# A change to a kernel

A Trainium2 kernel in raw Bass. Each change is traced through the code before it is run; then its result is given, and at the end why.

## The inputs

From the reference program:

~~~python
D_MODEL = 1024
BATCH = 1
SEQ = 256
DEPTH = 2
N_MIXERS = 3
CHUNK = 64
D_FF = 2816
LN_EPS = 1e-5
NORM_EPS = 1e-6
DN_ALPHA = (2 * DEPTH) ** 0.25
DN_BETA = (8 * DEPTH) ** -0.25
GLA_HEADS = 4
GLA_DK = D_MODEL // (2 * GLA_HEADS)
GLA_DV = D_MODEL // GLA_HEADS
GLA_KEY = GLA_HEADS * GLA_DK
GLA_VAL = GLA_HEADS * GLA_DV
GLA_RANK = 16
GLA_TAU = 16.0
GLA_SPLITS = (GLA_KEY, GLA_KEY, GLA_VAL, GLA_VAL, GLA_RANK)
RET_HEADS = 4
RET_DK = D_MODEL // RET_HEADS
RET_DV = 2 * D_MODEL // RET_HEADS
RET_KEY = RET_HEADS * RET_DK
RET_VAL = RET_HEADS * RET_DV
RET_SPLITS = (RET_KEY, RET_KEY, RET_VAL, RET_VAL)
ROPE_BASE = 10000.0
SSD_INNER = 2 * D_MODEL
SSD_HEADDIM = 64
SSD_HEADS = SSD_INNER // SSD_HEADDIM
SSD_GROUPS = 4
SSD_HPG = SSD_HEADS // SSD_GROUPS
SSD_STATE = 128
SSD_CONV = 4
SSD_CONV_DIM = SSD_INNER + 2 * SSD_GROUPS * SSD_STATE
SSD_SPLITS = (SSD_INNER, SSD_CONV_DIM, SSD_HEADS)
N_LAYERS_A = len(range(0, DEPTH, N_MIXERS))
DEPTH_2 = 1
HEAD_DIM = 64
def setup_inputs(seed=0):
    out = dict(first_inputs(seed))
    for name, value in second_inputs(seed + 1).items():
        if name != "x":
            out[name + "_2"] = value
    return out
def setup_inputs(seed=0):
    import zlib
    import numpy as np
    out = dict(_drawn_inputs(seed))
    spreads = {}
    factors = {'gla_b_gate': 5.616,
     'gla_norm_g': 8.0,
     'ret_norm_g': 24.624,
     'b_forget_2': 64.0,
     'ln1_b_2': 2.925,
     'ln2_b_2': 2.869}
    for name, (base, spread) in spreads.items():
        noise = np.random.default_rng([zlib.crc32(name.encode()), seed]).standard_normal(out[name].shape)
        drawn = base * np.exp(spread * noise) if base else spread * noise
        out[name] = __import__('jax').numpy.asarray(drawn.astype(out[name].dtype))
    for name, factor in factors.items():
        out[name] = (out[name] * factor).astype(out[name].dtype)
    return out
~~~

## The kernel

This version passes the check below. Parts that the changes do not touch are left out, as marked.

~~~python
from contextlib import ExitStack
import concourse.bass as bass
import numpy as np
from concourse import mybir
F32 = mybir.dt.float32
F32R = mybir.dt.float32r
U32 = mybir.dt.uint32
ALU = mybir.AluOpType
ACT = mybir.ActivationFunctionType
AX_X = mybir.AxisListType.X
P = 128
D = 1024
TOK = 256
TB = TOK // P
KC = D // P
NCOL = 512
# ... lines 17 to 20 left out
GLA_HEADS, GLA_DK, GLA_DV, GLA_RANK, GLA_TAU = 4, 128, 256, 16, 16.0
# ... lines 22 to 35 left out
GLA_UNITS, RET_UNITS, SEC_UNITS = 6, 12, 11
N_FFN0 = 0
N_GLA = N_FFN0 + FFN_TILES
N_GLA_OUT = N_GLA + 2 * GLA_UNITS
# ... lines 40 to 50 left out
def build(nc, io):
    ctx = ExitStack()
    with ctx:
        def sb(name, shape, dt=F32, where=ctx):
            return where.enter_context(nc.sbuf_tensor(name, shape, dt))
        def sem(name):
            return ctx.enter_context(nc.semaphore(name))
# ... lines 58 to 60 left out
        x_hi = sb("operand_hi", [P, KC, TOK], F32R)
        x_lo = sb("operand_lo", [P, KC, TOK], F32R)
# ... lines 63 to 75 left out
        rstd = sb("rstd", [P, 8])
        minus_half = sb("minus_half", [P, 8])
        bank = ctx.enter_context(nc.psum_tensor("psum", [P, 8, NCOL], F32))
        acc = bank[:, 0:4, :]
# ... lines 80 to 87 left out
        with ExitStack() as ph:
            g_qT = sb("gla_qT", [P, GLA_HEADS, TOK], F32, ph)
            g_kT = sb("gla_kT", [P, GLA_HEADS, TOK], F32, ph)
            g_v = sb("gla_v", [P, TB, D], F32, ph)
            g_r = sb("gla_r", [P, TB, D], F32, ph)
# ... lines 93 to 160 left out
        pair_free = [sem("pair_free0"), sem("pair_free1")]
# ... lines 162 to 165 left out
        var_ready, rstd_ready = sem("var_ready"), sem("rstd_ready")
        xn_ready, resid_ready = sem("xn_ready"), sem("resid_ready")
        rows_loaded = sem("rows_loaded")
        turned, turned_hi, operand_ready = sem("turned"), sem("turned_hi"), sem("operand_ready")
# ... lines 170 to 180 left out
        ss_ready, gate_ready, mixed = sem("ss_ready"), sem("gate_ready"), sem("mixed")
# ... lines 182 to 198 left out
        pairs = [work[:, 0:2, :], work[:, 2:4, :]]
        quarter_pair = [pairs[0], pairs[0], pairs[1], pairs[0]]
        ret_hi = lambda c: r_hi2[:, c:c + 2, :] if c < KC else x_hi[:, c - KC:c - KC + 2, :]
        block_acc = lambda tb: acc[:, 2 * tb:2 * tb + 2, :]
        slot_of = lambda n: n % RING
        order = ["ln1", "gla", "ln2", "ln3", "ln4", "ret", "ln5", "ln6", "mrg", "ln7"]
        turns, at = {"x": 0}, KC // 2
        for what in order:
# ... lines 207 to 240 left out
        def _(pool):
            step = [0]
            def link(ins):
                step[0] += 1
                ins.then_inc(pool_step, 1)
                pool.wait_ge(pool_step, step[0])
            powers = [0]
            def inverse_root(out, var, scale, eps, n):
# ... lines 249 to 251 left out
                nc.gpsimd.tensor_tensor(out, out, minus_half[:, 0:n], ALU.pow).then_inc(rstd_ready, 1)
            link(nc.gpsimd.memset(minus_half[:, :], -0.5))
            def split_lo(n):
                s = slot_of(n)
                pool.wait_ge(hi_split, n + 1)
                pool.wait_ge(lo_split, n)
                nc.gpsimd.tensor_tensor(w_lo[:, s, :], raw[:, s, :], w_hi[:, s, :].bitcast(F32),
                                        ALU.subtract).then_inc(lo_split, 1)
# ... lines 260 to 263 left out
            def residual(tb, alpha):
                nc.gpsimd.tensor_scalar(resid[:, tb, :], xn[:, tb, :], alpha, 0.0, ALU.mult, ALU.add).then_inc(resid_ready, 1)
# ... lines 266 to 282 left out
            def gate_gain(tb, heads):
# ... lines 284 to 286 left out
                last.then_inc(gate_ready, 1)
# ... lines 288 to 298 left out
            for u in range(4):
                for j in range(2):
# ... lines 301 to 304 left out
                    nc.gpsimd.tensor_tensor(qk[:, 0, :], by_cos[:, 0, :], by_sin[:, 1, :], ALU.subtract)
                    nc.gpsimd.tensor_tensor(qk[:, 1, :], by_sin[:, 0, :], by_cos[:, 1, :], ALU.add).then_inc(rope_done, 1)
            pool.wait_ge(ret_loaded, 32)
            def head_gain(h):
                pool.wait_ge(unit_copied, 3 + h)
                for tb in range(TB):
                    cols = slice(h * RET_DV, (h + 1) * RET_DV)
                    last = nc.gpsimd.tensor_tensor(r_g[:, tb, cols], r_g[:, tb, cols], r_gain, ALU.mult)
                last.then_inc(gate_ready, 1)
            head_gain(0)
            inverse_root(rstd[:, 0:4], mv[:, 0:4, 1], 1.0, NORM_EPS, 4)
            head_gain(1)
            inverse_root(rstd[:, 4:8], mv[:, 4:8, 1], 1.0, NORM_EPS, 4)
# ... lines 318 to 321 left out
            for br in range(2):
                for g, (tb, heads) in enumerate(groups):
                    pool.wait_ge(weight_ready, 3 * br + g + 1)
                    for h in heads:
                        p = a_p[:, h, block_cols(tb)]
                        last = nc.gpsimd.tensor_scalar(p, p, a_sum[:, tb, h:h + 1], 0.0, ALU.mult, ALU.add)
# ... lines 328 to 331 left out
        def _(act):
            step = [0]
            def link(ins):
                step[0] += 1
                ins.then_inc(act_step, 1)
                act.wait_ge(act_step, step[0])
            def split_hi(n, i=0):
                if n >= N_TILES:
                    return
                s = slot_of(n)
                act.wait_ge(weight_loaded[s], i * 16 + 16 * (n // RING + 1))
                if n >= RING:
                    act.wait_ge(weights_used, i * RING + (n - RING + 1))
                nc.scalar.activation(w_hi[:, s, :], raw[:, s, :], ACT.Copy).then_inc(hi_split, 1)
            def turn_hi(what, hi, banks, swap=0):
                for b in banks:
# ... lines 348 to 359 stand in the diff
                    link(nc.scalar.activation(squares[:, :], xn[:, tb, :], ACT.Square, bias=scaled_mean[:, tb:tb + 1],
                                              scale=D ** -0.5, accum_out=variance[:, tb:tb + 1]))
                    act.sem_inc(var_ready, 1)
                    if ln == 8:
                        continue
                    if tb == 0:
                        split_hi(end + 1)
                    rows_hi(f"ln{ln}", tb, block_acc(tb))
                    if tb == 0:
                        split_hi(end + 2)
            def ffn(n0, f):
# ... lines 371 to 374 left out
                def hidden_hi(j, slot, src, i=0):
                    nc.scalar.activation(hid_hi[:, 2 * slot:2 * slot + 2, :], src, ACT.Copy).then_inc(hid_hi_done, 1)
# ... lines 377 to 394 left out
            def unit(n, u, out, func=ACT.Copy, scale=1.0):
# ... lines 396 to 398 left out
                ins = nc.scalar.activation(out, src, func, scale=scale)
                ins.then_inc(pair_free[u % 2], 1)
                split_hi(n + 4)
            act.dma_start(ident, io["constants"][:, 0, :]).then_inc(ident_loaded, 16)
            rows_hi("x", 0, block_acc(0))
            split_hi(0)
            split_hi(1)
            rows_hi("x", 1, block_acc(1))
            split_hi(2)
            ffn(N_FFN0, 0)
            for dst, name in ((g_tail, "gla_w_low"), (g_wg, "gla_w_gate"), (g_bg, "gla_b_gate"),
                              (g_cst, "gla_constants")):
                act.dma_start(dst[tuple([slice(None)] * len(dst.shape))], io[name]).then_inc(gla_loaded, 16)
            act.dma_start(g_gain[:, :], io["gla_gain"].to_broadcast([P, GLA_DV])).then_inc(gla_loaded, 16)
# ... lines 413 to 415 left out
            nc.scalar.activation(g_tail_hi[:, :, :], g_tail[:, :, :], ACT.Copy).then_inc(tail_hi_done, 1)
            unit(n, 0, g_v[:, :, 0:512])
            act.wait_ge(low_ready, 1)
            nc.scalar.activation(g_low[:, :], acc[0:GLA_RANK, 0, 0:TOK], ACT.Copy).then_inc(low_copied, 1)
            flat = lambda t: t.rearrange("p h t -> p (h t)")
            unit(n + 2, 1, g_v[:, :, 512:1024])
            act.wait_ge(naz_ready, 1)
            link(nc.scalar.activation(g_t[:, :, :], g_t[:, :, :], ACT.Exp))
            nc.scalar.activation(g_t[:, :, :], g_t[:, :, :], ACT.Ln, bias=1.0).then_inc(ln1p_ready, 1)
            unit(n + 4, 2, as_pair(g_qT[:, :, :]), scale=GLA_DK ** -0.5)
            act.wait_ge(cum_ready, 1)
            nc.scalar.activation(g_up[:, :, :], g_cum[:, :, :], ACT.Exp, scale=1.0 / GLA_TAU)
            nc.scalar.activation(g_dn[:, :, :], g_cum[:, :, :], ACT.Exp, scale=-1.0 / GLA_TAU)
            nc.scalar.activation(g_end[:, :, :], g_end[:, :, :], ACT.Exp, scale=1.0 / GLA_TAU).then_inc(exp_ready, 1)
            unit(n + 6, 3, as_pair(g_kT[:, :, :]))
            split_hi(n + 11)
            for tb in range(TB):
                act.wait_ge(kend_turned, tb + 1)
                nc.scalar.activation(g_kend[:, tb, :], acc[:, 3 * tb, :], ACT.Copy).then_inc(kend_copied, 1)
            def gate_copied(u):
                act.wait_ge(pair_free[u % 2], u // 2 + 1)
                act.sem_inc(unit_copied, 1)
            def square_sums(tb):
                act.wait_ge(gla_o, tb + 1)
                for h in range(GLA_HEADS):
                    src = acc[:, 2 * tb + h // 2, (h % 2) * GLA_DV:(h % 2 + 1) * GLA_DV]
                    link(nc.scalar.activation(g_junk[:, :], src, ACT.Square,
                                              accum_out=g_ss[:, 4 * tb + h:4 * tb + h + 1]))
                act.sem_inc(var_ready, 1)
            act.wait_ge(weights_used, n + 10)
            nc.scalar.activation(g_r[:, :, 0:512], pairs[0], ACT.Silu).then_inc(pair_free[0], 1)
            gate_copied(4)
            split_hi(n + 12)
            split_hi(n + 13)
            square_sums(0)
# ... lines 451 to 462 stand in the diff
            ffn(N_FFN2, 2)
            act.dma_start(r_cst[:, :], io["ret_constants"]).then_inc(ret_loaded, 16)
            layer_norm(4, N_RET)
            n = N_RET
            unit(n, 0, r_v[:, :, 0:512])
            for u in range(1, 5):
                n += 2
                split_hi(n + 3)
# ... lines 471 to 477 left out
            def quarter_hi(h):
                for b in range(2):
                    act.wait_ge(turned, turns["ret"] + 2 * h + b + 1)
                    nc.scalar.activation(ret_hi(4 * h + 2 * b).rearrange("p c t -> p (c t)"), quarter_pair[h][:, b, :],
                                         ACT.Copy).then_inc(turned_hi, 1)
            for u in range(8, 12):
# ... lines 484 to 487 left out
                nc.scalar.activation(r_g[:, :, (u - 8) * 512:(u - 7) * 512], pairs[u % 2], ACT.Silu).then_inc(pair_free[u % 2], 1)
                act.wait_ge(pair_free[u % 2], 3 + u // 2 + 1)
                act.sem_inc(unit_copied, 1)
# ... lines 491 to 504 left out
            def part(u, out, scale=1.0, mid=None):
                split_hi(n + 2 * u + 3)
                if mid:
                    mid()
                act.wait_ge(weights_used, n + 2 * u + 2)
                nc.scalar.activation(out, pairs[u % 2], ACT.Copy, scale=scale).then_inc(pair_free[u % 2], 1)
# ... lines 511 to 516 left out
            def copy_sums():
                act.wait_ge(cum_f, 1)
                nc.scalar.activation(a_c[:, :, :], acc[:, 1, 0:TB * HEADS].rearrange("p (t h) -> p t h", t=TB), ACT.Copy)
                nc.scalar.activation(a_cT[:, :], acc[0:HEADS, 0, 0:TOK], ACT.Copy, scale=-1.0).then_inc(cT_copied, 1)
# ... lines 521 to 527 left out
            def pt_copy(br, heads):
                for h in heads:
                    act.wait_ge(p_turned, 8 * br + h + 1)
                    nc.scalar.activation(a_pt[:, h, :], acc[:, h % 4, 0:CAUSAL], ACT.Copy).then_inc(pt_act, 1)
            def out_hi(br):
                act.wait_ge(o_ready, br + 1)
                nc.scalar.activation(as_pair(a_oh[:, 4 * br:4 * br + 4, :]), acc[:, 0:2, :], ACT.Copy).then_inc(o_hi_done, 1)
# ... lines 535 to 544 left out
            def gate(j):
                kind, half, b = merge[j]
# ... lines 547 to 551 left out
                ins.then_inc(pair_free[u % 2], 1)
                act.wait_ge(pair_free[u % 2], pair_count(u))
                act.sem_inc(sig_done, 1)
            act.wait_ge(att_loaded, 48)
            nc.scalar.activation(a_tail_hi[:, :, :], a_tail[:, :, :], ACT.Copy).then_inc(tail_hi_done, 1)
# ... lines 557 to 560 left out
            nc.scalar.activation(a_ki[0:rows, :], acc[0:rows, 0, 0:TOK], ACT.Copy).then_inc(small_copied, 1)
            def copy_small():
                act.wait_ge(small_turned, 1)
                nc.scalar.activation(a_wf[:, :, :], acc[:, 1, 0:64].rearrange("p (t c) -> p t c", t=TB)[:, :, 0:24],
                                     ACT.Copy).then_inc(wf_copied, 1)
# ... lines 566 to 637 left out
            def hidden2_hi(slot, src):
                nc.scalar.activation(hid_hi[:, 4 * slot:4 * slot + 4, :].rearrange("p (a b) t -> p a (b t)", a=2), src,
                                     ACT.Copy).then_inc(hid_hi_done, 1)
# ... lines 641 to 662 left out
        def _(dve):
# ... lines 664 to 668 left out
            def link(ins):
                dve.wait_ge(dve_step, mark(ins))
            def split_lo(n, i=0):
                if n >= N_TILES:
                    return
                s = slot_of(n)
                dve.wait_ge(hi_split, i * RING + (n + 1))
                nc.vector.tensor_tensor(w_lo[:, s, :], raw[:, s, :], w_hi[:, s, :].bitcast(F32),
                                        ALU.subtract).then_inc(lo_split, 1)
            def turn_lo(what, hi, lo, banks, swap=0):
                for b in banks:
                    dve.wait_ge(turned_hi, turns[what] + b + 1)
# ... lines 681 to 692 stand in the diff
                    if tb == 0:
                        dve.wait_ge(acc_ready, ln)
                    else:
                        dve.wait_ge(weights_used, end)
                    dve.wait_ge(resid_ready, 2 * (ln - 1) + tb + 1)
                    link(nc.vector.scalar_tensor_tensor(
                        out=xn[:, tb, :], in0=acc[:, 2 * tb:2 * tb + 2, :].rearrange("p a b -> p (a b)"), scalar=scale,
                        in1=resid[:, tb, :], op0=ALU.mult, op1=ALU.add, accum_out=row_sum[:, tb:tb + 1]))
                    nc.vector.tensor_scalar(scaled_mean[:, tb:tb + 1], row_sum[:, tb:tb + 1], -D ** -1.5, None,
                                            ALU.mult).then_inc(mean_ready, 1)
                    link(nc.vector.tensor_scalar(minus_mean[:, tb:tb + 1], row_sum[:, tb:tb + 1], -1.0 / D, None, ALU.mult))
                    link(nc.vector.scalar_tensor_tensor(
                        out=resid[:, tb, :], in0=xn[:, tb, :], scalar=minus_mean[:, tb:tb + 1], in1=ln_rows[:, 0, :],
                        op0=ALU.add, op1=ALU.mult))
                    count[0] += 1
                    dve.wait_ge(rstd_ready, count[0])
                    for b in range(2):
                        cols = slice(b * NCOL, (b + 1) * NCOL)
                        nc.vector.scalar_tensor_tensor(
                            out=xn[:, tb, cols], in0=resid[:, tb, cols], scalar=ln_rstd[:, tb:tb + 1],
                            in1=ln_rows[:, 1, cols], op0=ALU.mult, op1=ALU.add).then_inc(xn_ready, 1)
                    if ln < 8:
                        rows_lo(f"ln{ln}", tb, block_acc(tb))
# ... lines 716 to 718 left out
            count = [0]
            def ffn(n0, f):
                j0 = f * FFN_STEPS
                def hidden(j, up, i=0):
                    dve.wait_ge(silu_done, i * 4 + j + 1)
                    nc.vector.tensor_tensor(hid[:, 0:2, :], silu_g[:, :, :], up, ALU.mult).then_inc(hid_done, 1)
                def hidden_lo(j, slot, src, i=0):
                    dve.wait_ge(hid_hi_done, i * 4 + j + 1)
                    nc.vector.tensor_tensor(hid_lo[:, 2 * slot:2 * slot + 2, :], src,
                                            hid_hi[:, 2 * slot:2 * slot + 2, :].bitcast(F32),
                                            ALU.subtract).then_inc(hid_ready, 1)
# ... lines 730 to 754 left out
            def tail_lo(lo, whole, hi, count):
                dve.wait_ge(tail_hi_done, count)
                nc.vector.tensor_tensor(lo[:, :, :], whole[:, :, :], hi[:, :, :].bitcast(F32), ALU.subtract).then_inc(tail_ready, 1)
# ... lines 758 to 761 left out
            link(nc.vector.memset(g_s[:, :, :, :], 0.0))
            split_lo(n + 5)
            dve.wait_ge(z_ready, 1)
            for h in range(GLA_HEADS):
                last = nc.vector.tensor_scalar(g_z[:, h, :], acc[:, 1 + h // 2, (h % 2) * TOK:(h % 2 + 1) * TOK],
                                               g_bg[:, h:h + 1], None, ALU.add)
            link(last)
            nc.vector.scalar_tensor_tensor(out=g_t[:, :, :], in0=g_z[:, :, :], scalar=-1.0, in1=g_z[:, :, :],
                                           op0=ALU.mult, op1=ALU.min).then_inc(naz_ready, 1)
            split_lo(n + 6)
            dve.wait_ge(ln1p_ready, 1)
            link(nc.vector.scalar_tensor_tensor(out=g_z[:, :, :], in0=g_z[:, :, :], scalar=0.0, in1=g_t[:, :, :],
                                                op0=ALU.min, op1=ALU.subtract))
            for h in range(GLA_HEADS):
                last = nc.vector.tensor_tensor_scan(g_cum[:, h, :], chunk_keep, g_z[:, h, :], 0.0, ALU.mult, ALU.add)
            link(last)
            cum_c = g_cum[:, :, :].rearrange("p h (c t) -> p (h c) t", t=CHUNK)
            nc.vector.tensor_tensor(g_end[:, :, :].rearrange("p h (c t) -> p (h c) t", t=CHUNK),
                                    cum_c[:, :, CHUNK - 1:CHUNK].to_broadcast([P, 16, CHUNK]), cum_c,
                                    ALU.subtract).then_inc(cum_ready, 1)
# ... lines 782 to 784 left out
            for pair in pair_free:
                dve.wait_ge(pair, 2)
            nc.vector.tensor_tensor(g_qT[:, :, :], g_qT[:, :, :], g_up[:, :, :], ALU.mult)
            nc.vector.tensor_tensor(g_end[:, :, :], g_kT[:, :, :], g_end[:, :, :], ALU.mult)
            nc.vector.tensor_tensor(g_dn[:, :, :], g_kT[:, :, :], g_dn[:, :, :], ALU.mult).then_inc(dec_ready, 1)
# ... lines 790 to 796 left out
            def state(c):
                dve.wait_ge(upd_ready, c + 1)
                src = (block_acc(1) if c == 0 else pairs[0]).rearrange("p a (b v) -> p (a b) v", b=2)
                if c == 0:
                    nc.vector.tensor_copy(g_state[:, 0], src).then_inc(state_ready, 1)
                    return
                dve.wait_ge(state_ready, c)
                for h in range(GLA_HEADS):
                    end = c * CHUNK + CHUNK - 1
                    last = nc.vector.scalar_tensor_tensor(out=g_state[:, c, h, :], in0=g_state[:, c - 1, h, :],
# ... lines 807 to 833 stand in the diff
            ffn(N_FFN2, 2)
            layer_norm(4, N_RET, 0.5)
            n = N_RET
            split_lo(n + 3)
            split_lo(n + 4)
            dve.wait_ge(ret_loaded, 16)
            for u in range(4):
                n += 2
                split_lo(n + 3)
                dve.wait_ge(weights_used, n + 2)
                for j in range(2):
# ... lines 845 to 847 left out
                    nc.vector.tensor_tensor(r_rot[:, j, 0], src, cos.rearrange("p (b t) -> p b t", b=1)
                                            .to_broadcast([P, 2, TOK]), ALU.mult)
                    last = nc.vector.tensor_tensor(r_rot[:, j, 1], src, sin.rearrange("p (b t) -> p b t", b=1)
                                                   .to_broadcast([P, 2, TOK]), ALU.mult)
                    last.then_inc(rot_ready, 1)
                dve.wait_ge(rot_ready, 2 * u + 2)
                dve.sem_inc(pair_free[(u + 1) % 2], 1)
                split_lo(n + 4)
            for u in range(5, 8):
# ... lines 857 to 859 left out
                if u == 5:
                    for h in range(RET_HEADS):
                        dve.wait_ge(rs_ready, h + 1)
                        nc.vector.tensor_tensor(r_s[:, h, :], acc[:, h, 0:CAUSAL], decay[:, h, :],
                                                ALU.mult).then_inc(rs_decayed, 1)
            n = N_RET_OUT
            def output_moments(tb):
# ... lines 867 to 869 left out
                link(last)
# ... lines 871 to 873 left out
            def normed_output(tb):
                count[0] += 1
                dve.wait_ge(rstd_ready, count[0])
                for h in range(RET_HEADS):
                    i = 4 * tb + h
                    cols = slice(h * RET_DV, (h + 1) * RET_DV)
                    last = nc.vector.tensor_scalar(r_o[:, tb, cols], acc[:, h, :], mv[:, i, 0:1], rstd[:, i:i + 1],
                                                   ALU.subtract, ALU.mult)
                link(last)
                dve.sem_inc(ret_normed, 1)
            def gated_head(h):
                dve.wait_ge(gate_ready, 2 * TB + h + 1)
                cols = slice(h * RET_DV, (h + 1) * RET_DV)
                nc.vector.tensor_tensor(r_o[:, :, cols], r_o[:, :, cols], r_g[:, :, cols], ALU.mult).then_inc(mixed, 1)
            def quarter_lo(h):
                for b in range(2):
                    c = 4 * h + 2 * b
                    dve.wait_ge(turned_hi, turns["ret"] + 2 * h + b + 1)
                    flat = lambda t: t.rearrange("p c t -> p (c t)")
                    nc.vector.tensor_tensor(flat(r_lo[:, c:c + 2, :]), quarter_pair[h][:, b, :],
                                            flat(ret_hi(c)).bitcast(F32), ALU.subtract).then_inc(operand_ready, 1)
# ... lines 895 to 923 left out
            def index_scores(p):
                dve.wait_ge(relu_done, p + 1)
                tb, first = dot_passes[p]
# ... lines 927 to 938 left out
                dve.sem_inc(dots_used, 1)
# ... lines 940 to 944 left out
            def logits(br, g):
# ... lines 946 to 954 left out
                for h in heads:
                    b, i = h % 2, (h - heads[0]) // 2
                    src = acc[:, 2 * ((g + br) % 2) + b, i * width:(i + 1) * width]
                    last = nc.vector.tensor_tensor_reduce(
                        out=a_p[:, h, cols], in0=src, in1=a_p[:, h, cols] if br == 0 else causal[:, cols],
                        scale=1.0, scalar=-3.4e38, op0=ALU.add, op1=ALU.max, accum_out=a_max[:, 0, tb, h:h + 1])
                link(last)
                hs = slice(heads[0], heads[-1] + 1)
                if br == 0:
                    nc.vector.tensor_scalar(a_max[:, 1, tb, hs], a_max[:, 0, tb, hs], -1.0, None, ALU.mult).then_inc(max_ready, 1)
# ... lines 965 to 967 left out
                nc.vector.tensor_tensor(a_max[:, 1, tb, hs], a_c[:, tb, hs], a_max[:, 0, tb, hs], ALU.subtract).then_inc(max_ready, 1)
# ... lines 969 to 977 left out
            def out_lo(br):
                dve.wait_ge(o_hi_done, br + 1)
                part = lambda t: as_pair(t[:, 4 * br:4 * br + 4, :])
                nc.vector.tensor_tensor(part(a_ol), acc[:, 0:2, :], part(a_oh).bitcast(F32), ALU.subtract).then_inc(o_done, 1)
            strict4 = strict.rearrange("p (h c) -> p h c", h=1).to_broadcast([P, 4, CAUSAL])
            z = acc[:, 0:4, 0:CAUSAL]
            def stick_logs(r):
# ... lines 985 to 989 left out
                nc.vector.tensor_tensor(a_pt[:, rows, :], a_pt[:, rows, :], strict4, ALU.mult).then_inc(sb_l, 1)
# ... lines 991 to 994 left out
            def stick_mask(r):
                dve.wait_ge(sb_exp, r + 1)
                rows = slice(4 * r, 4 * r + 4)
                nc.vector.tensor_tensor(a_p[:, rows, :], a_p[:, rows, :], strict4, ALU.mult).then_inc(sb_a, 1)
            def gate_product(j):
                kind, half, b = merge[j]
                u = SEC_UNITS + j
                dve.wait_ge(weights_used, merge_tile[j] + 1)
                dve.wait_ge(sig_done, 1 + [m for m in merge if m[0] == "gate"].index(("gate", half, b)))
                dst = merged[:, :, half * NCOL:(half + 1) * NCOL]
                link(nc.vector.tensor_tensor(gated if b else dst, sig_of(half, b), pairs[u % 2], ALU.mult))
                dve.sem_inc(up_used, 1)
                dve.sem_inc(pair_free[u % 2], 1)
                if b:
                    link(nc.vector.tensor_tensor(dst, dst, gated, ALU.add))
                if b == 2:
                    dve.sem_inc(merged_ready, 1)
# ... lines 1012 to 1017 left out
            nc.vector.scalar_tensor_tensor(out=a_lf[:, 1], in0=a_lf[:, 0], scalar=-1.0, in1=a_lf[:, 0],
                                           op0=ALU.mult, op1=ALU.min).then_inc(lf_in, 1)
            split_lo(n + 6)
            dve.wait_ge(lf_ln, 1)
            nc.vector.scalar_tensor_tensor(out=a_lf[:, 2], in0=a_lf[:, 0], scalar=0.0, in1=a_lf[:, 1],
                                           op0=ALU.min, op1=ALU.subtract).then_inc(lf_ready, 1)
# ... lines 1024 to 1110 left out
            def square(j, up, i=0):
                dve.wait_ge(silu_done, i * 3 + j + 1)
                nc.vector.tensor_tensor(as_pair(hid[:, :, :]), as_pair(hid[:, :, :]), up, ALU.mult).then_inc(hid_done, 1)
            def hidden2_lo(j, slot, src, i=0):
                dve.wait_ge(hid_hi_done, i * 3 + j + 1)
                part = lambda t: as_pair(t[:, 4 * slot:4 * slot + 4, :])
                nc.vector.tensor_tensor(part(hid_lo), src, part(hid_hi).bitcast(F32), ALU.subtract).then_inc(hid_ready, 1)
# ... lines 1118 to 1136 left out
        def _(pe):
# ... lines 1138 to 1146 left out
            def turn_rows(what, src, tb, banks, ready, value):
                def turn_bank(b):
                    pe.wait_ge(ready, value(b))
                    for j in range(4):
                        c = 4 * b + j
                        ins = nc.tensor.transpose(banks[:, b, j * P:(j + 1) * P], src[:, tb, c * P:(c + 1) * P], ident)
                    ins.then_inc(turned, 1)
                return (lambda: turn_bank(0)), (lambda: turn_bank(1))
            def turn_normed(ln, tb):
                return turn_rows(f"ln{ln}", xn, tb, block_acc(tb), xn_ready, lambda b: 4 * (ln - 1) + 2 * tb + b + 1)
            def first_unit(n, out, what, turn_second):
                for tb in range(TB):
                    t = slice(tb * P, (tb + 1) * P)
                    for s in range(2):
                        slot = slot_of(n + s)
                        pe.wait_ge(lo_split, n + s + 1)
                        pe.wait_ge(operand_ready, turns[what] + 2 * tb + s + 1)
                        for k in range(4):
                            c = 4 * s + k
                            cols = slice(k * NCOL, (k + 1) * NCOL)
                            last = three(out[:, tb, :], x_hi[:, c, t], x_lo[:, c, t], w_hi[:, slot, cols], w_lo[:, slot, cols],
# ... lines 1168 to 1172 left out
            def tokens_unit(n, out, i=0, between={}):
                for s in range(2):
                    slot = slot_of(n + s)
                    pe.wait_ge(lo_split, i + (n + s + 1))
                    for k in range(4):
                        c = 4 * s + k
                        if c in between:
                            between[c]()
                        cols = slice(k * NCOL, (k + 1) * NCOL)
                        for tb in range(TB):
                            t = slice(tb * P, (tb + 1) * P)
                            last = three(out[:, tb, :], x_hi[:, c, t], x_lo[:, c, t], w_hi[:, slot, cols], w_lo[:, slot, cols],
                                         c == 0, c == KC - 1)
                    last.then_inc(weights_used, 1)
            def features_unit(n, out, i=0, between={}):
                for s in range(2):
                    slot = slot_of(n + s)
                    pe.wait_ge(lo_split, i + (n + s + 1))
                    for k in range(4):
# ... lines 1192 to 1194 left out
                        for b in range(4):
                            cols = slice(k * NCOL + b * P, k * NCOL + (b + 1) * P)
                            last = three(out[:, b // 2, (b % 2) * TOK:(b % 2 + 1) * TOK], w_hi[:, slot, cols], w_lo[:, slot, cols],
                                         x_hi[:, c, :], x_lo[:, c, :], c == 0 and b % 2 == 0, c == KC - 1)
                    last.then_inc(weights_used, 1)
            def down(n, h_hi, h_lo, chunks, first, final, i=0, ready=None):
                slot = slot_of(n)
                pe.wait_ge(lo_split, i + (n + 1))
                for k, c in enumerate(chunks):
                    if ready is not None:
                        pe.wait_ge(operand_ready, ready + c // 2 + 1)
                    for tb in range(TB):
                        t = slice(tb * P, (tb + 1) * P)
                        for half in range(2):
                            cols = slice(k * D + half * NCOL, k * D + (half + 1) * NCOL)
# ... lines 1210 to 1216 stand in the diff
                        slot = slot_of(n + s)
                        pe.wait_ge(lo_split, n + s + 1)
                        pe.wait_ge(ready, value(tb, s))
# ... lines 1220 to 1228 stand in the diff
                                last = three(acc[:, 2 * tb + half, :], h_hi[:, c, t], h_lo[:, c, t], w_hi[:, slot, cols],
                                             w_lo[:, slot, cols], first and s == 0 and k == 0,
                                             final is not None and s == 1 and k == 1, inner)
                        if tb == TB - 1:
                            last.then_inc(weights_used, 1)
                    if tb == 0 and final is not None:
                        last.then_inc(acc_ready, 1)
            def turn_hidden(j, cols):
# ... lines 1237 to 1245 left out
            def ffn(n0, f):
# ... lines 1247 to 1258 left out
                product_pair(n0 + FFN_TILES - 2, hid_ready, lambda tb, s: j0 + FFN_STEPS - 1 + s, hidden_chunks((1, 2), 2),
                             final=(1, 3, 4, 6)[f])
            pe.wait_ge(ident_loaded, 16)
            for turn_bank in turn_rows("x", xn, 0, block_acc(0), x_loaded[0], lambda b: 16):
                turn_bank()
            for _ in range(3):
                mm(work[:, 3, :], ident, xn[:, 0, 0:NCOL], start=True, stop=True)
            first_unit(N_FFN0, pairs[0], "x", turn_rows("x", xn, 1, block_acc(1), x_loaded[1], lambda b: 16))
# ... lines 1267 to 1270 left out
            for c in range(KC):
                last = three(acc[:, 0, 0:TOK], g_tail_hi[:, c, :], g_tail_lo[:, c, :], x_hi[:, c, :], x_lo[:, c, :],
                             c == 0, c == KC - 1)
            last.then_inc(low_ready, 1)
            def gate_logits():
                pe.wait_ge(low_copied, 1)
                for h in range(GLA_HEADS):
# ... lines 1278 to 1280 left out
            def chunk_scores():
                pe.wait_ge(dec_ready, 1)
                for tb in range(TB):
                    for h in range(GLA_HEADS):
                        last = nc.tensor.transpose(acc[:, 3 * tb, h * P:(h + 1) * P], g_end[:, h, tb * P:(tb + 1) * P], ident)
                    last.then_inc(kend_turned, 1)
                for tb in range(TB):
                    t = slice(tb * P, (tb + 1) * P)
                    for h in range(GLA_HEADS):
# ... lines 1290 to 1292 left out
            def update(c, out):
                rows, tb = slice((c % 2) * CHUNK, (c % 2 + 1) * CHUNK), c // 2
                for h in range(GLA_HEADS):
                    last = mm(out[:, h // 2, (h % 2) * GLA_DV:(h % 2 + 1) * GLA_DV],
                              g_kend[rows, tb, h * GLA_DK:(h + 1) * GLA_DK], g_v[rows, tb, h * GLA_DV:(h + 1) * GLA_DV],
                              start=(h % 2 == 0), stop=True, skip_group_check=True)
                last.then_inc(upd_ready, 1)
            def gla_out(tb, h):
                return acc[:, 2 * tb + h // 2, (h % 2) * GLA_DV:(h % 2 + 1) * GLA_DV]
            def within_chunks(tb):
                for h in range(GLA_HEADS):
                    mm(gla_out(tb, h), g_s[:, tb, h, :], g_v[:, tb, h * GLA_DV:(h + 1) * GLA_DV],
                       start=(h % 2 == 0), stop=False, skip_group_check=True)
            def from_state(c):
                rows, tb = slice((c % 2) * CHUNK, (c % 2 + 1) * CHUNK), c // 2
                pe.wait_ge(state_ready, c)
                for h in range(GLA_HEADS):
                    last = mm(gla_out(tb, h)[rows], g_qT[:, h, c * CHUNK:(c + 1) * CHUNK], g_state[:, c - 1, h, :],
                              start=False, stop=True, skip_group_check=True)
                return last
            def second_chunk():
                pe.wait_ge(state_ready, 1)
                pe.wait_ge(pair_free[0], 3)
                update(1, pairs[0])
                from_state(1).then_inc(gla_o, 1)
                within_chunks(1)
            tokens_unit(n + 2, pairs[1], between={4: gate_logits})
            for u, between in ((2, {}), (3, {}), (4, {4: chunk_scores})):
                pe.wait_ge(pair_free[u % 2], u // 2)
# ... lines 1322 to 1340 stand in the diff
            ffn(N_FFN2, 2)
            n = N_RET
            normed_unit(n, pairs[0], 4)
            def head_scores():
                pe.wait_ge(rope_done, 8)
                for h in range(RET_HEADS):
                    for kb, cols in ((0, slice(0, TOK)), (1, slice(TOK, CAUSAL))):
                        for c in range(2):
                            last = mm(acc[:, h, cols], r_qk[:, 1, 2 * h + c, kb * P:(kb + 1) * P],
                                      r_qk[:, 0, 2 * h + c, kb * P:TOK], start=(c == 0), stop=(c == 1))
                    last.then_inc(rs_ready, 1)
            def head_outputs(tb):
                if tb == 0:
                    pe.wait_ge(rs_decayed, RET_HEADS)
                    pe.wait_ge(pair_free[1], 3 + 4)
                else:
                    pe.wait_ge(ret_normed, 1)
                for h in range(RET_HEADS):
                    for kb in range(tb + 1):
                        cols = slice(tb * P, (tb + 1) * P) if kb == 0 else slice(TOK, CAUSAL)
                        last = mm(acc[:, h, :], r_s[:, h, cols], r_v[:, kb, h * RET_DV:(h + 1) * RET_DV],
# ... lines 1362 to 1368 stand in the diff
                        ins = nc.tensor.transpose(quarter_pair[h][:, c // 2, at:at + P],
                                                  r_o[:, tb, (4 * h + c) * P:(4 * h + c + 1) * P], ident)
                    if c % 2:
                        ins.then_inc(turned, 1)
            def first_quarter():
                pe.wait_ge(pair_free[0], 9)
                turn_quarter(0)
            between = {8: {4: lambda: head_outputs(0)}, 11: {4: first_quarter}}
            for u in range(1, RET_UNITS):
                if u >= 2:
                    pe.wait_ge(pair_free[u % 2], 3 + u // 2)
                if u == 10:
                    head_outputs(1)
                (features_unit if u < 5 else tokens_unit)(n + 2 * u, pairs[u % 2], between=between.get(u, {}))
                if u == 5:
                    head_scores()
            def ret_product(j):
                c = 2 * j
                at = c % KC
                down(N_RET_OUT + j, r_hi2 if c < KC else x_hi, r_lo[:, c - at:c - at + KC, :], range(at, at + 2), j == 0, False,
                     ready=turns["ret"] + (c - at) // 2)
            pe.wait_ge(operand_ready, turns["ret"] + 2)
# ... lines 1391 to 1393 left out
            pe.wait_ge(pair_free[1], 9)
            turn_quarter(2)
            ret_product(1)
            pe.wait_ge(operand_ready, turns["ret"] + 4)
# ... lines 1398 to 1400 left out
            product_pair(N_RET_OUT + 6, operand_ready, lambda tb, s: turns["ret"] + 7 + s,
                         [(x_hi, r_lo[:, KC:2 * KC, :], c) for c in range(4, 8)], final=5)
# ... lines 1403 to 1405 left out
            def await_pair(u):
                if u >= 2:
                    pe.wait_ge(pair_free[u % 2], pair_count(u - 2))
# ... lines 1409 to 1411 left out
            def small():
                pe.wait_ge(tail_ready, 2)
                for c in range(KC):
                    last = three(acc[:, 0, 0:TOK], a_tail_hi[:, c, :], a_tail_lo[:, c, :], x_hi[:, c, :], x_lo[:, c, :],
# ... lines 1416 to 1423 left out
            def dots(p):
                if p >= 2:
                    pe.wait_ge(relu_done, p - 1)
                tb, first = dot_passes[p]
                pe.wait_ge(pair_free[1 if first < 8 else 0], pair_count(1 if first < 8 else 2))
# ... lines 1429 to 1505 left out
            def merge_unit(j, between={}):
                kind, half, b = merge[j]
# ... lines 1508 to 1524 left out
            def turn_merged(half):
                pe.wait_ge(merged_ready, half + 1)
                for c in range(4 * half, 4 * half + 4):
# ... lines 1528 to 1530 left out
                    if c % 2:
                        ins.then_inc(turned, 1)
# ... lines 1533 to 1644 left out
def _constants():
# ... lines 1646 to 1651 left out
    gla = np.concatenate([keep] + [same] * GLA_HEADS, 1).astype(f)
# ... lines 1653 to 1662 left out
    before = np.concatenate([i[:, None] < t[None, :], i[:, None] < i[None, :]], 1)
    att = np.stack([np.where(gap >= 0, 0.0, NEG), -gap, before], 1).astype(f)
    return square, gla, ret, att
def kernel(**inputs):
# ... lines 1667 to 1670 left out
    square, gla, ret, att = _constants()
# ... lines 1672 to 1699 left out
~~~

## The check

Each version is built for the chip and then run in the instruction-level simulator with its race detector on. The run must end, and the outputs must be finite and agree with the reference within bounds. A version can fail by a data race, a semaphore race, a deadlock, NaN or inf, wrong values, a read of memory that it has not written, or a refusal by the build. The simulator fills memory that was never written with NaN and refuses most reads of bytes that still belong to an earlier tile.

## Change 1, to the kernel above

~~~diff
--- before.py
+++ after.py
@@ -348,12 +348,13 @@
                     act.wait_ge(turned, turns[what] + b + 1)
                     nc.scalar.activation(hi[:, 2 * b:2 * b + 2, :].rearrange("p c t -> p (c t)"), work[:, (b + swap) % 4, :],
                                          ACT.Copy).then_inc(turned_hi, 1)
+            def bank_hi(count, tb, b, bank):
+                act.wait_ge(turned, count)
+                nc.scalar.activation(x_hi[:, 4 * b:4 * b + 4, tb * P:(tb + 1) * P], bank.rearrange("p (c t) -> p c t", c=4),
+                                     ACT.Copy).then_inc(turned_hi, 1)
             def rows_hi(what, tb, banks):
                 for b in range(2):
-                    act.wait_ge(turned, turns[what] + 2 * tb + b + 1)
-                    nc.scalar.activation(x_hi[:, 4 * b:4 * b + 4, tb * P:(tb + 1) * P],
-                                         banks[:, b, :].rearrange("p (c t) -> p c t", c=4),
-                                         ACT.Copy).then_inc(turned_hi, 1)
+                    bank_hi(turns[what] + 2 * tb + b + 1, tb, b, banks[:, b, :])
             def layer_norm(ln, end):
                 for tb in range(TB):
                     act.wait_ge(mean_ready, 2 * (ln - 1) + tb + 1)
@@ -451,12 +452,15 @@
             act.wait_ge(weights_used, n + 12)
             nc.scalar.activation(g_r[:, :, 512:1024], pairs[1], ACT.Silu).then_inc(pair_free[1], 1)
             gate_copied(5)
+            gla_hi = lambda tb, b: bank_hi(turns["gla"] + 2 * b + tb + 1, tb, b, pairs[tb][:, b, :])
+            gla_hi(0, 0)
+            square_sums(1)
             split_hi(n + 14)
-            rows_hi("gla", 0, pairs[1])
-            square_sums(1)
-            rows_hi("gla", 1, pairs[0])
-            for j in range(2):
-                split_hi(N_GLA_OUT + j + 3)
+            gla_hi(1, 0)
+            gla_hi(0, 1)
+            split_hi(n + 15)
+            gla_hi(1, 1)
+            split_hi(n + 16)
             layer_norm(2, N_FFN1)
             ffn(N_FFN1, 1)
             layer_norm(3, N_FFN2)
@@ -681,12 +685,14 @@
                     pair = lambda t: t[:, 2 * b:2 * b + 2, :].rearrange("p c t -> p (c t)")
                     nc.vector.tensor_tensor(pair(lo), work[:, (b + swap) % 4, :], pair(hi).bitcast(F32),
                                             ALU.subtract).then_inc(operand_ready, 1)
+            def bank_lo(count, tb, b, bank):
+                dve.wait_ge(turned_hi, count)
+                part = lambda t: t[:, 4 * b:4 * b + 4, tb * P:(tb + 1) * P]
+                nc.vector.tensor_tensor(part(x_lo), bank.rearrange("p (c t) -> p c t", c=4), part(x_hi).bitcast(F32),
+                                        ALU.subtract).then_inc(operand_ready, 1)
             def rows_lo(what, tb, banks):
                 for b in range(2):
-                    dve.wait_ge(turned_hi, turns[what] + 2 * tb + b + 1)
-                    part = lambda t: t[:, 4 * b:4 * b + 4, tb * P:(tb + 1) * P]
-                    nc.vector.tensor_tensor(part(x_lo), banks[:, b, :].rearrange("p (c t) -> p c t", c=4),
-                                            part(x_hi).bitcast(F32), ALU.subtract).then_inc(operand_ready, 1)
+                    bank_lo(turns[what] + 2 * tb + b + 1, tb, b, banks[:, b, :])
             def layer_norm(ln, end, scale):
                 dve.wait_ge(rows_loaded, 32 * ln)
                 for tb in range(TB):
@@ -807,27 +813,42 @@
                                                           scalar=g_up[:, h, end:end + 1], in1=src[:, h, :],
                                                           op0=ALU.mult, op1=ALU.add)
                 last.then_inc(state_ready, 1)
-            def gated_output(tb):
-                count[0] += 1
-                dve.wait_ge(rstd_ready, count[0])
-                dve.wait_ge(gate_ready, TB + tb + 1)
+            def gated_output(tb, half):
+                other = slice(2 * GLA_DV, 4 * GLA_DV)
+                if half == 0:
+                    count[0] += 1
+                    dve.wait_ge(rstd_ready, count[0])
+                dve.wait_ge(gate_ready, TB * half + tb + 1)
+                if half:
+                    nc.vector.tensor_tensor(g_v[:, tb, other], g_v[:, tb, other], g_r[:, tb, other], ALU.mult).then_inc(mixed, 1)
+                    return
                 for h in range(GLA_HEADS):
                     cols = slice(h * GLA_DV, (h + 1) * GLA_DV)
-                    last = nc.vector.scalar_tensor_tensor(
-                        out=g_v[:, tb, cols], in0=acc[:, 2 * tb + h // 2, (h % 2) * GLA_DV:(h % 2 + 1) * GLA_DV],
-                        scalar=rstd[:, 4 * tb + h:4 * tb + h + 1], in1=g_r[:, tb, cols], op0=ALU.mult, op1=ALU.mult)
-                last.then_inc(mixed, 1)
+                    o = acc[:, 2 * tb + h // 2, (h % 2) * GLA_DV:(h % 2 + 1) * GLA_DV]
+                    scale = rstd[:, 4 * tb + h:4 * tb + h + 1]
+                    if h < 2:
+                        nc.vector.scalar_tensor_tensor(out=g_v[:, tb, cols], in0=o, scalar=scale, in1=g_r[:, tb, cols],
+                                                       op0=ALU.mult, op1=ALU.mult)
+                    else:
+                        last = nc.vector.tensor_scalar(g_v[:, tb, cols], o, scale, None, ALU.mult)
+                link(last)
+                dve.sem_inc(mixed, 1)
+            gla_lo = lambda tb, b: bank_lo(turns["gla"] + 2 * b + tb + 1, tb, b, pairs[tb][:, b, :])
             state(0)
+            state(1)
             split_lo(n + 13)
-            state(1)
-            gated_output(0)
             state(2)
-            rows_lo("gla", 0, pairs[1])
+            gated_output(0, 0)
+            gla_lo(0, 0)
+            gated_output(1, 0)
+            gated_output(0, 1)
+            gla_lo(1, 0)
             split_lo(n + 14)
-            gated_output(1)
-            rows_lo("gla", 1, pairs[0])
-            for j in range(2):
-                split_lo(N_GLA_OUT + j + 3)
+            gated_output(1, 1)
+            gla_lo(0, 1)
+            split_lo(n + 15)
+            gla_lo(1, 1)
+            split_lo(n + 16)
             layer_norm(2, N_FFN1, 1.0)
             ffn(N_FFN1, 1)
             layer_norm(3, N_FFN2, 0.5)
@@ -1210,7 +1231,7 @@
                             last = three(acc[:, 2 * tb + half, :], h_hi[:, c, t], h_lo[:, c, t], w_hi[:, slot, cols],
                                          w_lo[:, slot, cols], first and k == 0, final and k == len(chunks) - 1)
                 last.then_inc(weights_used, 1)
-            def product_pair(n, ready, value, chunks, first=False, final=None, between=None):
+            def product_pair(n, ready, value, chunks, first=False, final=None, between={}):
                 for tb in range(TB):
                     t = slice(tb * P, (tb + 1) * P)
                     for s in range(2):
@@ -1220,9 +1241,7 @@
                         for k in range(2):
                             h_hi, h_lo, c = chunks[2 * s + k]
                             for half in range(2):
-                                inner = (None, None)
-                                if between and (tb, s, k, half) == (0, 1, 1, 0):
-                                    inner = between
+                                inner = between.get((tb, s, k, half), (None, None))
                                 if final is not None and final < 8 and (tb, s, k, half) == (1, 1, 1, 1):
                                     inner = turn_normed(final, 0)
                                 cols = slice(k * D + half * NCOL, k * D + (half + 1) * NCOL)
@@ -1322,19 +1341,25 @@
                 (features_unit if u < 4 else tokens_unit)(n + 2 * u, pairs[u % 2], between=between)
             pe.wait_ge(kend_copied, TB)
             pe.wait_ge(gs_masked, TB)
-            update(0, block_acc(1))
-            within_chunks(0)
             pe.wait_ge(pair_free[1], 2)
-            tokens_unit(n + 10, pairs[1], between={4: second_chunk})
-            from_state(2)
-            update(2, pairs[0])
-            for turn_bank in turn_rows("gla", g_v, 0, pairs[1], mixed, lambda b: 1):
-                turn_bank()
+            def first_chunk():
+                update(0, block_acc(1))
+                within_chunks(0)
+            def third_chunk():
+                from_state(2)
+                update(2, pairs[0])
+            tokens_unit(n + 10, pairs[1], between={0: first_chunk, 3: second_chunk, 6: third_chunk})
             from_state(3).then_inc(gla_o, 1)
-            product_pair(N_GLA_OUT, operand_ready, lambda tb, s: turns["gla"] + 2 * tb + 1, [(x_hi, x_lo, c) for c in range(4)],
-                         first=True, between=turn_rows("gla", g_v, 1, pairs[0], mixed, lambda b: 2))
-            product_pair(N_GLA_OUT + 2, operand_ready, lambda tb, s: turns["gla"] + 2 * tb + 2,
-                         [(x_hi, x_lo, c) for c in range(4, 8)], final=2)
+            def turn_gla(tb, b):
+                if tb:
+                    pe.wait_ge(pair_free[1], 3)
+                turn_rows("gla", g_v, tb, pairs[tb], mixed, lambda b: 2 * b + tb + 1)[b]()
+            turn_gla(0, 0)
+            product_pair(N_GLA_OUT, operand_ready, lambda tb, s: turns["gla"] + tb + 1, [(x_hi, x_lo, c) for c in range(4)],
+                         first=True, between={(0, 1, 1, 0): (lambda: turn_gla(1, 0), None),
+                                              (1, 1, 1, 0): (lambda: turn_gla(0, 1), None)})
+            product_pair(N_GLA_OUT + 2, operand_ready, lambda tb, s: turns["gla"] + 2 + tb + 1,
+                         [(x_hi, x_lo, c) for c in range(4, 8)], final=2, between={(0, 1, 1, 0): (lambda: turn_gla(1, 1), None)})
             normed_unit(N_FFN1, pairs[0], 2)
             ffn(N_FFN1, 1)
             normed_unit(N_FFN2, pairs[0], 3)
@@ -1362,7 +1387,7 @@
                                   start=(kb == 0), stop=(kb == tb))
                 last.then_inc(ret_o, 1)
             def turn_quarter(h):
-                pe.wait_ge(mixed, TB + h + 1)
+                pe.wait_ge(mixed, 2 * TB + h + 1)
                 for c in range(4):
                     for tb in range(TB):
                         at = (c % 2) * TOK + tb * P
~~~

### Trace

1. Inventory, in diff order.
- ACT: `bank_hi` is factored out of `rows_hi` (x_hi, `turned`, `turned_hi`).
- ACT GLA tail: four `gla_hi(tb, b)` calls, `square_sums(1)` and splits n+14..n+16 are reordered.
- DVE: `bank_lo` is factored out of `rows_lo` (x_lo, `operand_ready`).
- DVE: `gated_output(tb, half)` increments `mixed` four times instead of two; `state(1)` moves before `split_lo(n+13)`.
- PE: `product_pair` takes a dict `between`.
- PE: the chunk work moves inside unit 5 at c = 0, 3, 6; the transposes go per bank through `turn_gla`.
- PE: `turn_quarter` waits `2 * TB + h + 1`.

2. The helpers. `rows_hi` passes `turns[what] + 2 * tb + b + 1` and `banks[:, b, :]`, so the same instructions come out; `rows_lo` likewise. `gla_hi` and `gla_lo` use count 2b+tb+1: (0,0)=1, (1,0)=2, (0,1)=3, (1,1)=4. ACT issues them in that order, and so does DVE.

3. Order of `mixed`. DVE runs gated (0,0), (1,0), (0,1), (1,1), giving 1, 2, 3, 4. PE waits `2*b+tb+1` at turns (0,0), (1,0), (0,1), (1,1), also 1, 2, 3, 4. Each turn increments `turned` once, so four in all as before. `turn_quarter` h=0 now waits 5, which is the first RET increment after four. Any other waiter on `mixed` would be in left-out lines; none is printed.

4. Gate counts. Half 0 waits `gate_ready` 1 or 2, half 1 waits 3 or 4. The pool's calls of `gate_gain(tb, heads)` are left out. The removed wait was `TB + tb + 1` for all heads of tb, and RET starts at `2 * TB + h + 1`, so GLA makes four increments. That fits first-half heads for tb 0 and 1, then second-half heads; the order itself is not printed.

5. Data of `gated_output`. Half 0 covers all four heads from PSUM: h<2 multiplied by g_r, h≥2 only scaled into g_v columns 512:1024. Half 1 rereads those columns. Is that DVE read-after-write ordered? VectorE's drain does not make such a read safe, as the Trainium skill warns on its VectorE page, but `link(last)` waits on the last scaling before `sem_inc(mixed)`. The queue is in order, so that closes it. Operands are legal: one PSUM tensor each, with an SBUF scalar column `rstd`. Turn b=0 reads columns 0:512 only, while half 1 writes 512:1024, so they are disjoint.

6. Does DVE overwrite g_v while PE still reads it? Tb 0 is read by `update(0)`, `within_chunks(0)` and `update(1)`, all before `from_state(1).then_inc(gla_o, 1)`. ACT squares, pool makes rstd, and DVE waits `rstd_ready`. Tb 1 is read by `within_chunks(1)` and `update(2)`, before `from_state(3).then_inc(gla_o, 1)`. Matmuls complete in program order per the Trainium skill's TensorE page, so both are ordered.

7. Unit 5 by hand, taking banks 4,5 for pairs[0] and 6,7 for pairs[1].
- c=0: `update(0, block_acc(1))` writes banks 2,3 and `within_chunks(0)` banks 0,1. The waits on `kend_copied` and `gs_masked` still stand ahead.
- c=3: `second_chunk` waits `state_ready` 1 (state(0) has read 2,3) and `pair_free[0]` 3 (Silu of unit 4 has read 4,5). It writes 4,5, then 0,1, then 2,3.
- c=6: `from_state(2)` waits `state_ready` 2, so state(1) has read 4,5 before `update(2, pairs[0])`.
- After: `from_state(3)` waits 3, so state(2) has read 4,5.
ACT's `square_sums(0)` reads 0,1, which PE does not write in that time. The unit's own sums sit in 6,7, so no start flag touches an open group.

8. Does moving the chunks into unit 5 deadlock? state(0) needs `update(0)`, now behind `lo_split` n+11, and c=6 lies behind n+12. The splits of n+10..n+12 are in left-out lines. DVE's next printed split is n+13, so the earlier tiles come before state(0) or on another engine. state(1) needs only c=3, in tile n+10. `split_lo(n+13)` needs ACT's `split_hi(n+13)`, issued before `square_sums(0)`. state(2) needs c=6, which needs state(1), already ahead of that split. ACT's `weights_used` n+12 wait needs c=6 only. No cycle appears.

9. The output product. Turn (0,0) writes bank 4 after `state_ready` 3. Gated (0,0) needs rstd 1, then gla_hi/gla_lo (0,0) give `operand_ready` 1, and tb 0 starts on banks 0,1. Have ACT and DVE finished there? Half 0 read all four heads before gla_lo(0,0), so yes.
- At (0,1,1,0), turn (1,0) waits `pair_free[1]` 3 (Silu of unit 5) and `mixed` 2. Mixed 2 needs `square_sums(1)`, which follows only gla_hi(0,0) and a `gla_o` already given.
- tb 1 waits operand 2: gla_lo(1,0) follows gated (1,0), the last reader of banks 2,3.
- At (1,1,1,0), turn (0,1) writes bank 5 after `mixed` 3, which depends on nothing later in PE.

10. Second product: tiles n+14 and n+15 wait `lo_split` n+15 and n+16. `split_hi(n+14)` precedes gla_hi(1,0) and `split_hi(n+15)` follows gla_hi(0,1). RING is left out; if it is 4, these need `weights_used` n+11 and n+12, both given by unit 5, and n+16 needs n+13, given in the first product at tb 1, s 0. DVE's `split_lo(n+15)` sits between gla_lo(0,1) and gla_lo(1,1), and neither waits on tile n+15 being consumed. The first pair has `final=None`, so `acc_ready` comes once.

11. x_hi reuse: gla_hi(0,0) overwrites x_hi after a transpose queued behind unit 5's matmuls, whose completion orders it. The later calls write other chunk or token ranges, so none touches an area under read. Next, `normed_unit(N_FFN1, pairs[0], 2)` writes 4,5 after PE waited operand 4, so gla_lo has left both pairs.

12. The `inner` tuple now may be `(lambda, None)`. The body of `three` is left out; `(None, None)` was already accepted, so empty entries are plausible for each place. `turn_normed` still overrides only at (1,1,1,1), a key no new dict uses.

13. Weighing: no fault found. The riskiest new access is `update(2, pairs[0])` inside unit 5 against state(1)'s read of banks 4,5, closed by `pe.wait_ge(state_ready, c)` in `from_state(2)`. Left-out pool order and split placement keep some doubt, with a deadlock the likeliest alternative. The forecast is a pass.

Verdict before the run: it passes the check (chance of passing: 86 in 100).

### Result

The version passed the check.

## Why change 1 passed

A near version failed with a data race:

~~~text
PsumBankConflict: PSUM bank conflict (core 0): DVE READ(psum) and the earlier PE WRITE(psum) both use PSUM bank 1, partitions 0-31, and nothing orders them: the earlier instruction is PE instruction #1793 and engine DVE is only synchronized with PE instructions through #1775.
Prior Instruction I-4783 :  PE Matmult out=[dt.float32@psum_set+512:[[4096, 128], [1, 512]]] in=[dt.float32r@weights_hi_set+2560:[[6144, 128], [1, 512]], dt.float32r@operand_lo_set+512:[[2048, 128], [1, 128]]] start_tensor_calc=False stop_tensor_calc=False tile_size=(128, 128) tile_position=(0, 0) 
[cut]
~~~

From that version to this one:

~~~diff
--- before.py
+++ after.py
@@ -815,14 +815,23 @@
                 last.then_inc(state_ready, 1)
             def gated_output(tb, half):
+                other = slice(2 * GLA_DV, 4 * GLA_DV)
                 if half == 0:
                     count[0] += 1
                     dve.wait_ge(rstd_ready, count[0])
                 dve.wait_ge(gate_ready, TB * half + tb + 1)
-                for h in (2 * half, 2 * half + 1):
+                if half:
+                    nc.vector.tensor_tensor(g_v[:, tb, other], g_v[:, tb, other], g_r[:, tb, other], ALU.mult).then_inc(mixed, 1)
+                    return
+                for h in range(GLA_HEADS):
                     cols = slice(h * GLA_DV, (h + 1) * GLA_DV)
-                    last = nc.vector.scalar_tensor_tensor(
-                        out=g_v[:, tb, cols], in0=acc[:, 2 * tb + h // 2, (h % 2) * GLA_DV:(h % 2 + 1) * GLA_DV],
-                        scalar=rstd[:, 4 * tb + h:4 * tb + h + 1], in1=g_r[:, tb, cols], op0=ALU.mult, op1=ALU.mult)
-                last.then_inc(mixed, 1)
+                    o = acc[:, 2 * tb + h // 2, (h % 2) * GLA_DV:(h % 2 + 1) * GLA_DV]
+                    scale = rstd[:, 4 * tb + h:4 * tb + h + 1]
+                    if h < 2:
+                        nc.vector.scalar_tensor_tensor(out=g_v[:, tb, cols], in0=o, scalar=scale, in1=g_r[:, tb, cols],
+                                                       op0=ALU.mult, op1=ALU.mult)
+                    else:
+                        last = nc.vector.tensor_scalar(g_v[:, tb, cols], o, scale, None, ALU.mult)
+                link(last)
+                dve.sem_inc(mixed, 1)
             gla_lo = lambda tb, b: bank_lo(turns["gla"] + 2 * b + tb + 1, tb, b, pairs[tb][:, b, :])
             state(0)
~~~

The likeliest break is the moment the output product starts to overwrite `acc` banks 0 and 1. PE starts tb 0 at `turns["gla"] + tb + 1`, the increment of `gla_lo(0, 0)`. `gated_output(0, 1)` comes later on DVE. So no read of bank 0 or 1 may be left in the half-1 call.

The near version left one: its loop `for h in (2 * half, 2 * half + 1)` read heads 2 and 3 of tb 0, that is bank 1, in `gated_output(0, 1)`. The message names that pair of accesses: a DVE read and a PE matmul write on bank 1. The matmul's operands, offset 512 in `operand_lo` and offset 2560 in `weights_hi` (2048 + 512), fit chunk 2, tokens 0 to 127, half 1 of the first product.

Here half 0 runs `for h in range(GLA_HEADS)` and scales heads 2 and 3 into `g_v`; half 1 multiplies SBUF by SBUF. `link(last)` then precedes `dve.sem_inc(mixed, 1)`, so all four reads are complete before the turn that leads to operand 1. For tb 1, `gated_output(1, 0)` likewise precedes `gla_lo(1, 0)`.

The rule is in the message, and the Trainium skill's PSUM page agrees: two engines on one bank and quadrant must be ordered.

On a chip. No chip run of this version is shown, and a pass in the simulator leaves that open.

The trace in hindsight. Step 9 decided it: "Half 0 read all four heads before gla_lo(0,0)". The near version breaks exactly there. Step 13 ranked banks 4 and 5 as riskiest instead, where the order did hold.

Step 8 is false in "The splits of n+10..n+12 are in left-out lines": ACT's are printed, as `split_hi(n + 4)` inside `unit(n + 6, 3, ...)`, `split_hi(n + 11)` and `split_hi(n + 12)`. What is not printed is who issues the matching lo splits, so their place was a guess.

Step 10 supposed a RING of 4. The message's 6144-element weight stride over 2048 per slot makes 3 likely; the waits become n+12, n+13 and n+14, all still given in time.

Steps 4 and 12 rested on left-out lines; the pass settles both for the simulator.

To carry over. When an epilogue is split so that a matmul can start after its first part, list every PSUM bank that the matmul writes and the later part still reads, and check that the increment the matmul waits on follows those reads.
